# A change to a kernel

A Trainium2 kernel in raw Bass. Each change is traced through the code before it is run; then its result is given, and at the end why.

## The inputs

From the reference program:

~~~python
D_MODEL = 1024
BATCH = 1
SEQ = 512
DEPTH = 2
N_EVEN = (DEPTH + 1) // 2
N_ODD = DEPTH // 2
A_HEADS = 8
HEAD_DIM = 64
A_WIDTH = A_HEADS * HEAD_DIM
ATTN_BLOCK = 128
B_WIDTH = D_MODEL // 2
B_BLOCKS = 8
B_BLOCK_DIM = B_WIDTH // B_BLOCKS
CONV_WIDTH = 4
RG_C = 8.0
IN_AB = 3 * A_WIDTH + A_HEADS + 2 * B_WIDTH
C_WIDTH = 2 * D_MODEL
C_GROUPS = 8
C_GROUP_DIM = C_WIDTH // C_GROUPS
C_CHUNK = 128
MEM_LEN = 256
X_HEADS = 4
X_HEAD_DIM = D_MODEL // X_HEADS
N_GROUPS = 4
EXPERTS_PER_GROUP = 8
N_EXPERTS = N_GROUPS * EXPERTS_PER_GROUP
TOP_K = 2
D_EXPERT = D_MODEL // 2
EPS = 1e-6
kernel_name = "hybrid_fox_rglru_gmlp_hmoe"
~~~

The reference program's inputs, by name, type and shape:

~~~text
x: float32 [1, 512, 1024]
mem: float32 [1, 256, 1024]
norm_mix: float32 [2, 1024]
norm_cross: float32 [2, 1024]
norm_mem: float32 [2, 1024]
norm_ffn: float32 [2, 1024]
ab_w_in: float32 [1, 1024, 2568]
ab_f_bias: float32 [1, 8]
ab_q_gain: float32 [1, 64]
ab_k_gain: float32 [1, 64]
ab_conv_w: float32 [1, 4, 512]
ab_conv_b: float32 [1, 512]
ab_wa: float32 [1, 8, 64, 64]
ab_ba: float32 [1, 512]
ab_wx: float32 [1, 8, 64, 64]
ab_bx: float32 [1, 512]
ab_lambda: float32 [1, 512]
ab_w_out: float32 [1, 1024, 1024]
c_w_in: float32 [1, 1024, 4096]
c_b_in: float32 [1, 4096]
c_v_gain: float32 [1, 2048]
c_w_s: float32 [1, 8, 128, 128]
c_b_s: float32 [1, 8, 128]
c_w_out: float32 [1, 2048, 1024]
x_wq: float32 [2, 1024, 1024]
x_wkv: float32 [2, 1024, 2048]
x_wo: float32 [2, 1024, 1024]
x_q_gain: float32 [2, 256]
x_k_gain: float32 [2, 256]
moe_wg: float32 [2, 1024, 4]
moe_bg: float32 [2, 4]
moe_we: float32 [2, 1024, 32]
moe_be: float32 [2, 32]
moe_w_gate: float32 [2, 32, 1024, 512]
moe_w_up: float32 [2, 32, 1024, 512]
moe_w_down: float32 [2, 32, 512, 1024]
~~~

## The kernel

This version passes the check below. Parts that the changes do not touch are left out, as marked.

~~~python
from contextlib import ExitStack
import concourse.bass as bass
from concourse import mybir
F32 = mybir.dt.float32
F32R = mybir.dt.float32r
U32 = mybir.dt.uint32
I32 = mybir.dt.int32
ACT = mybir.ActivationFunctionType
ALU = mybir.AluOpType
AX = mybir.AxisListType
P = 128
D = 1024
KD = D // P
T = 512
TM = T // P
MEM = 256
MM = MEM // P
LAYERS = 2
# ... lines 19 to 29 left out
C_GROUPS, C_DIM = 8, 256
GROUPS, PER_GROUP = 4, 8
EXPERTS = GROUPS * PER_GROUP
FE = 512
KF = FE // P
SLOTS = 64
# ... lines 36 to 38 left out
PAIRS = EXPERTS // 2
BATCHES = PAIRS // 2
STAGES = 6
OVER = 26
# ... lines 43 to 55 stand in the diff
THIN = (KD - 1) * 2 * ROUTES + ROUTES + P
STEPS = 4
def dense_plan():
    plan, unit = {}, 0
    for layer in range(LAYERS):
        dense = ([("in", 10), ("out", 4)] if layer % 2 == 0 else [("cin", 16), ("cout", 8)])
        for name, units in dense + [("kv", 6), ("xq", 4), ("kv3", 2), ("xo", 4)]:
            plan[name, layer] = (unit, units)
            unit += units
        plan["moe", layer] = (unit, EXPERTS * 6)
        unit += EXPERTS * 6
    return plan
PLAN = dense_plan()
def filled(b):
    return SLOTS if b < 2 else CAP
def by_expert(ap, n):
    return ap.rearrange("p (e s) -> p e s", s=SLOTS)[:, :, 0:n]
def ring_plan():
    where, nth, last, prev, loads = {}, {}, {}, {}, [0] * (MOE_RING + 1)
    for (name, layer), (u0, n) in PLAN.items():
        if name == "moe":
            for s in range(RING, MOE_RING + 1):
                last.pop(s, None)
        for unit in range(u0, u0 + n):
# ... lines 80 to 86 stand in the diff
    return where, nth, prev
SLOT, NTH_LOAD, USED_BY = ring_plan()
STEP0 = {}
# ... lines 90 to 159 left out
def program(nc, A, out):
    ctx = ExitStack()
    with ctx:
# ... lines 163 to 169 left out
        def sb(name, shape, dt=F32, over=None, skip=0):
            if over is None:
                off = at[0]
                at[0] += -(-width(shape) // 32) * 32
            else:
                off = spot[over][0] + skip
                assert skip + width(shape) <= spot[over][1], (name, over)
            spot[name] = (off, width(shape))
            return nc.alloc_sbuf_tensor_at(name, shape, dt, offset=off)
# ... lines 179 to 181 left out
        ring = sb("ring", [P, RING, UNIT])
# ... lines 183 to 185 left out
        slot6 = sb("slot6", [P, UNIT], over="split_buf")
        acts = sb("acts", [P, 8192])
        ah = sb("ah", [P, KD, T], F32R, over="acts")
        al = sb("al", [P, KD, T], F32R, over="acts", skip=16384)
        nat = sb("nat", [P, 2, D])
        slot7 = sb("slot7", [P, UNIT], over="nat")
        gain = sb("gain", [P, 2, D])
        slot8 = sb("slot8", [P, UNIT], over="gain")
        ident = sb("ident", [P, P])
        before = sb("before", [P, P], F32R)
# ... lines 196 to 199 left out
        iota = sb("iota", [P, SLOTS])
        ids = sb("ids", [P, EXPERTS])
        fold = sb("fold", [2 * ROUTES, ROUTES])
# ... lines 203 to 208 stand in the diff
        mean, vnorm, rnorm, epsn = (norms[:, j, :, :] for j in range(4))
        gcols = sb("gcols", [P, 3 * LAYERS * KD])
        rx = sb("rx", [P, TM])
        xms = sb("xms", [P, 2, TM])
        xrs = sb("xrs", [P, TM])
        grow = sb("grow", [P, LAYERS, KD])
# ... lines 215 to 218 left out
        slot9 = sb("slot9", [P, UNIT], over="work")
        extra = sb("extra", [P, 16384])
# ... lines 221 to 245 left out
        E = 1024
# ... lines 247 to 273 left out
        uT = sb("uT", [P, 16, T], over="extra", skip=32 * E)
        gh = sb("gh", [P, 16, T], F32R, over="acts")
# ... lines 276 to 282 stand in the diff
        mem = sb("mem", [P, MM, D], over="nat")
        mem_junk = sb("mem_junk", [P, D], over="wblk")
# ... lines 285 to 291 left out
        ptX = [sb(f"ptX{h}", [P, MM, T], over="extra", skip=4 * h * E) for h in range(2)]
        lg = sb("lg", [P, TM, 36], over="extra", skip=20 * E)
# ... lines 294 to 318 left out
        yh = sb("yh", [P, D], F32R, over="acts", skip=0)
        yl = sb("yl", [P, D], F32R, over="acts", skip=4 * E)
        selT = sb("selT", [P, 2, T], F32R, over="acts", skip=8 * E)
        selr = sb("selr", [P, 2, T], over="acts", skip=8 * E)
        rank_src = sb("rank_src", [P, TM, P], over="acts", skip=8 * E)
        weight_src = sb("weight_src", [P, TM, P], over="acts", skip=10 * E)
# ... lines 325 to 327 left out
        rank_rows = sb("rank_rows", [P, T], over="extra", skip=30 * E)
        scale_rows = sb("scale_rows", [P, T], over="thin_w")
# ... lines 330 to 341 stand in the diff
        ps = ctx.enter_context(nc.psum_tensor("ps", [P, 8, 512], F32))
        ring_full = [sem(f"ring_full{i}") for i in range(MOE_RING + 1)]
        wh_ready, wl_ready, w_used = sem("wh_ready"), sem("wl_ready"), sem("w_used")
        acc_done = sem("acc_done")
# ... lines 346 to 358 left out
        S = {n: sem(n) for n in (
            "small_loaded0 small_loaded1 small_loaded2 small_hi small_lo "
            "f_z f_e f_ln negc_ready v_ready xb_ready sp_e sp_ln xc_ready rg_sig rg_l rg_exp rg_var "
            "rg_sqrt rec_ready rec_hi rec_lo gate_ready "
# ... lines 363 to 369 stand in the diff
        over_step = [sem(f"over_step{l}") for l in range(LAYERS)]
        chain, achain, pchain = sem("dve_chain"), sem("act_chain"), sem("pool_chain")
        settled = sem("settled")
        block = ctx.enter_context(nc.Block())
        x_in = A["x"].rearrange("b (m p) d -> p (b m) d", p=P)
        x_out = out.rearrange("b (m p) d -> p (b m) d", p=P)
        mem_in = A["mem"].rearrange("b (m p) d -> p (b m) d", p=P)
# ... lines 377 to 395 left out
        def expert_unit(l, q, j):
            stage, p = divmod(j, 2)
            if stage < 4:
                w = A["moe_w_gate" if stage < 2 else "moe_w_up"]
                src = w[l][bass.ds(q * 2 + p, 1)].rearrange("a (p k) f -> p (a k) f", p=P)
                return src[:, 4 * (stage % 2):4 * (stage % 2) + 4], 512
            src = A["moe_w_down"][l][bass.ds(q * 2 + p, 1)].rearrange("a (p k) f -> p (a k) f", p=P)
            return src[:, 2 * (stage - 4):2 * (stage - 4) + 2], 1024
        def units_before(unit):
            dense = sum(min(max(unit - u, 0), n) for (name, _), (u, n) in PLAN.items() if name != "moe")
# ... lines 406 to 412 stand in the diff
        def by_row(v):
            return v.rearrange("p (c k) -> p k c", k=KD)
# ... lines 415 to 426 left out
        def first_bank(name):
            return 4 * HALF[name] + (TURN_BANK[name[:2]][name[2]] if name[:2] in TURN_BANK else 0)
        def round_done(eng, name):
            if name[0] in DENSE:
                eng.wait_ge(w_used, first_step(*name) + steps_of(name[0]))
            else:
                eng.wait_ge(acc_done, PLAIN[name] + 1)
            return first_bank(name)
        def took(name):
            return taken[HALF[name]]
        def wait_taken(eng, name):
            eng.wait_ge(taken[HALF[name]], NTH[name] + 1)
# ... lines 439 to 452 left out
        def split_hi(act, pos, upto):
            for t in range(pos, upto):
                unit, s = unit_of_step(t)
# ... lines 456 to 458 left out
                if s == 0:
                    act.wait_ge(ring_full[SLOT[unit]], 16 * NTH_LOAD[unit])
                after(act, w_used, t - STAGE + 1)
                act.activation(wh[:, t % STAGE, :], ring[:, SLOT[unit], 512 * s:512 * (s + 1)],
                               ACT.Copy, **({} if g is None else dict(scale=g))).then_inc(wh_ready, 1)
            return max(pos, upto)
        def split_lo(dve, pos, upto):
            for t in range(pos, upto):
                unit, s = unit_of_step(t)
# ... lines 468 to 496 left out
        def _(sp):
            def free_slot(unit, l):
# ... lines 499 to 505 left out
                elif SLOT[unit] == RING:
                    sp.wait_ge(w_used, STEPS * units_before(unit)[0])
                elif SLOT[unit] == RING + 1:
                    sp.wait_ge(acc_done, PLAIN["nmem", l, MM - 1] + 1)
                    sp.wait_ge(squares, nats_upto("mem", l))
                elif SLOT[unit] == RING + 2:
                    sp.wait_ge(S["rec_ready"], 4)
                elif SLOT[unit] == RING + 3:
# ... lines 514 to 520 stand in the diff
                src, cols = dense_unit(name, l, u - PLAN[name, l][0])
                sp.dma_start(slot(u, cols), src).then_inc(ring_full[SLOT[u]], 16)
            sp.dma_start(x[:, 0, :], x_in[:, 0, :]).then_inc(x_loaded[0], 16)
# ... lines 524 to 526 left out
            for (name, l), (u0, n) in PLAN.items():
# ... lines 528 to 531 left out
                for q in range(PAIRS):
                    for j in range(2 * STAGES):
# ... lines 534 to 536 left out
                        sp.dma_start(slot(u, cols), src).then_inc(ring_full[SLOT[u]], 16)
# ... lines 538 to 541 left out
                with sp.If(n > CAP):
                    with sp.Fori(1, PASSES) as c:
                        with sp.If(n > c * CAP):
                            sp.wait_ge(stage_used, STAGES * PAIRS * (l + 1))
                            with sp.Fori(0, PAIRS) as e:
                                for part, k in enumerate((0, 10, 12)):
                                    sp.wait_ge(over_step[l], c * (OVER * PAIRS) + e * OVER + (1 - OVER * PAIRS + k))
                                    for j in range(4):
                                        src, cols = expert_unit(l, e, 4 * part + j)
                                        sp.dma_start(slot(u0 + OVER_AT[j], cols), src).then_inc(over_full[l], 16)
# ... lines 552 to 555 left out
            for m in range(TM):
                sp.wait_ge(S["half_out"], TM * (LAYERS - 1) + m + 1)
# ... lines 558 to 560 left out
        def _(pe):
# ... lines 562 to 596 left out
            def idle_products(bank, n):
                for _ in range(n):
                    pe.matmul(ps[:, bank, :].rearrange("p (a n) -> p a n", n=P), identr[:, :],
                              identr[:, :].unsqueeze(1).to_broadcast([P, TM, P]), start=True, stop=True)
# ... lines 601 to 603 left out
            def norm_T(kind, l, tiles):
                for m in tiles:
# ... lines 606 to 622 left out
                    mm.then_inc(acc_done, 1)
# ... lines 624 to 636 left out
            def thin_f(l):
# ... lines 638 to 646 left out
                norm_row(l, b + 1).then_inc(acc_done, 1)
            def x_turn(l, c, m):
                n = 2 * TM * l
                if c == 0:
                    pe.wait_ge(S["x_half"], TM * l + m + 1)
                else:
                    pe.wait_ge(res_added, TM * (2 * l + 1) + m + 1)
                    pe.wait_ge(S["xt_lo"], n + (TM if m < 3 else TM + 1))
# ... lines 655 to 657 left out
                mm.then_inc(S["xt_turned"], 1)
# ... lines 659 to 662 left out
            def routing(l):
                n = 2 * TM * l
                def products(c, low, tiles):
                    pe.wait_ge(S["xt_lo"] if low else S["xt_hi"], n + TM * c + tiles[1])
# ... lines 667 to 672 left out
                pe.wait_ge(S["xt_lo"], n + TM)
# ... lines 674 to 681 left out
                products(1, 1, (2, 4)).then_inc(acc_done, 1)
                b = begin(("logits", l, 0))
                for m in range(TM):
                    if m < TM - 1:
                        pe.wait_ge(S["lg_copied"], (TM - 1) * l + m + 1)
# ... lines 687 to 695 stand in the diff
                for m in range(1, TM):
                    mm = pe.matmul(ps[:, b, m * EXPERTS:TM * EXPERTS], ones[:, :], flat[:, 0:(TM - m) * EXPERTS],
                                   start=False, stop=(m == TM - 1))
                mm.then_inc(acc_done, 1)
                b = begin(("total", l, 0))
# ... lines 701 to 707 stand in the diff
                    pe.wait_ge(S["negc_ready"], 1)
                    for j in range(TM):
                        mm = pe.transpose(ps[:, b, j * A_HEADS:(j + 1) * A_HEADS], negc[:, j * P:(j + 1) * P],
                                          ident[0:A_HEADS, 0:A_HEADS])
                    mm.then_inc(acc_done, 1)
                def heads_turn(name, src, n):
                    b = begin((name, l, 0))
                    pe.wait_ge(heads_ready, n)
                    for g in range(A_PAIRS):
                        for m in range(TM):
                            mm = pe.transpose(ps[:, b + g, m * P:(m + 1) * P], src[:, m, g * P:(g + 1) * P], ident[:, :])
                    mm.then_inc(acc_done, 1)
                def row_of(h):
                    return identr[:, h:h + 1].to_broadcast([P, P])
                def tops(r):
                    def run():
# ... lines 724 to 739 left out
                        mm.then_inc(acc_done, 1)
                    return run
                def m_turn():
# ... lines 743 to 747 left out
                    mm.then_inc(acc_done, 1)
# ... lines 749 to 784 left out
                for g in range(2):
# ... lines 786 to 788 left out
                    mm.then_inc(acc_done, 1)
# ... lines 790 to 803 left out
            def gmlp(l):
                pe.wait_ge(S["y_added"], TM * PAIRS * l)
                def row():
                    b = begin(("rrow", l, 0))
                    norm_row(l, b).then_inc(acc_done, 1)
# ... lines 809 to 814 left out
                def spatial(r):
                    def run():
                        if r == 0:
                            begin(("mix", l, 0))
                            pe.wait_ge(S["v_scaled"], TM)
                            pe.wait_ge(S["wsT_ready"], 1)
# ... lines 821 to 836 left out
            def cross(l):
# ... lines 838 to 842 left out
                def k_turn(r):
                    def run():
# ... lines 845 to 850 left out
                        mm.then_inc(acc_done, 1)
# ... lines 852 to 975 left out
            def experts(l):
                u0 = PLAN["moe", l][0]
                q0, b0 = PAIRS * l, BATCHES * l
                for side in range(2):
                    half_taken(pe, ("total", l, 0), side)
                def unit(q, stage, p):
                    return u0 + 2 * STAGES * q + 2 * stage + p
                def loaded(q, stage):
                    for p in range(2):
                        u = unit(q, stage, p)
                        pe.wait_ge(ring_full[SLOT[u]], 16 * NTH_LOAD[u])
                    return lambda p: slot(unit(q, stage, p), 512 if stage < 4 else 1024)
                def do_gather(b, block, bank):
                    if block == 0:
                        pe.wait_ge(S["oh_ready"], b0 + b + 1)
                    if bank == GATHER:
                        after(pe, S["xg_ready"], 4 * (b0 + b) + block)
                        if b == 1 and block == 0:
                            pe.wait_ge(S["rows_ready"], 3 * (l + 1))
                    gather(b, bank, block).then_inc(S["x_gathered"], 1)
                def first_gathers():
                    pe.wait_ge(S["xn_hi"], 2 * TM * (l + 1))
# ... lines 998 to 1005 left out
                    for m in range(TM):
                        if m < TM - 1:
                            pe.wait_ge(S["oh_tile"], (TM - 1) * l + m + 1)
                        else:
                            pe.wait_ge(S["oh_ready"], b0 + 1)
                        for block in range(4):
                            add_half(xnh, False, m, block)
                    pe.wait_ge(S["xn_low"], 2 * (l + 1))
                    for blocks in ((0, 1), (2, 3)):
                        for m in range(TM):
                            pe.wait_ge(S["xn_lo"], 6 * l + 3 + m)
                            for block in blocks:
                                mm = add_half(xnl, True, m, block)
                                if m == TM - 1:
                                    mm.then_inc(S["x_gathered"], 1)
                def turn_rows():
                    pe.wait_ge(S["rows_src"], l + 1)
                    for bank, src in ((ROW_BANKS[0], rank_src), (ROW_BANKS[1], weight_src), (ROW_BANKS[2], scale_src)):
                        for m in range(TM):
                            mm = pe.transpose(ps[:, bank, m * P:(m + 1) * P], src[:, m, :], ident[:, :])
# ... lines 1026 to 1033 stand in the diff
                            pe.wait_ge(S["y_split"], 2 * (q0 + q) + half + 1)
                            mm = mix_half(q, 0, bank, half)
                    else:
# ... lines 1037 to 1040 left out
                def do_hidden(q, bank, part):
                    if bank == GATE:
                        pe.wait_ge(S["xg_ready"], 4 * (b0 + q // 2) + 2 * part + 2)
                        if part == 0:
# ... lines 1045 to 1051 stand in the diff
                    if part == 0:
                        pe.wait_ge(S["hT_ready"], q0 + q + 1)
                        after(pe, S["y_added"], 4 * (q0 + q) - 1)
# ... lines 1055 to 1062 left out
                def last_mix(q):
                    pe.wait_ge(S["selT_ready"], q0 + q + 1)
# ... lines 1065 to 1072 left out
                def pair(q):
# ... lines 1074 to 1076 left out
                        do_hidden(q, GATE, 0)
                    if q == 0:
                        all_taken(pe, ("nmix", l + 1, 0))
# ... lines 1080 to 1092 stand in the diff
                    if q:
                        do_mix(q - 1, 2, Y)
                    pe.wait_ge(S["h_ready"], q0 + q + 1)
                    after(pe, S["hT_ready"], q0 + q)
                    hidden_T().then_inc(S["hT_done"], 1)
                    if q:
                        do_mix(q - 1, 3, MIX)
# ... lines 1100 to 1105 left out
                    if more:
                        do_gather(b + 1, 2 * (q % 2) + 1, GATHER)
                    else:
# ... lines 1109 to 1114 stand in the diff
                pe.wait_ge(S["tab_ready"], l + 1)
                n = pe.value_load(mosti[0:1, 0:1], min_val=0, max_val=T)
                pair(PAIRS - 1)
                with pe.If(n > CAP):
                    pe.wait_ge(S["y_added"], TM * PAIRS * (l + 1))
                    with pe.Fori(1, PASSES) as c:
                        with pe.If(n > c * CAP):
                            with pe.Fori(0, PAIRS) as e:
# ... lines 1123 to 1139 left out
                                hidden_in(GATE, 0, 0, 1, lambda p: slot(u0 + OVER_AT[2 + p], 512)).then_inc(over_step[l], 1)
# ... lines 1141 to 1143 left out
                                hidden_in(UP, 0, 0, 1, lambda p: slot(u0 + OVER_AT[2 + p], 512)).then_inc(over_step[l], 1)
# ... lines 1145 to 1149 left out
                                down(1, lambda p: slot(u0 + OVER_AT[2 + p], 1024)).then_inc(over_step[l], 1)
                                for m in range(TM):
                                    pe.wait_ge(over_step[l], at_(18 + 2 * m))
                                    mix(0, m, MIX).then_inc(over_step[l], 1)
# ... lines 1154 to 1174 left out
        def _(act):
# ... lines 1176 to 1202 left out
            def tile_hi(name, dst, m, kts, k0=0):
                b = round_done(act, name)
                src = ps[:, b:b + -(-kts // 4), :].rearrange("p a (k n) -> p (a k) n", n=P)
                act.activation(dst[:, k0:k0 + kts, m * P:(m + 1) * P], src, ACT.Copy).then_inc(hi_ready, 1)
# ... lines 1207 to 1232 left out
            def fox(l, square):
# ... lines 1234 to 1247 left out
                def c_keys():
                    b = round_done(act, ("cT", l, 0))
                    act.activation(ckey[:, :], ps[:, b, 0:TM * A_HEADS], ACT.Copy).then_inc(took(("cT", l, 0)), 1)
# ... lines 1251 to 1254 left out
                def q_out():
# ... lines 1256 to 1260 left out
                    act.activation(negcr[0:A_HEADS, :], negc[:, :], ACT.Copy).then_inc(S["c_rows"], 1)
# ... lines 1262 to 1276 left out
                act.activation(negm[0:A_HEADS, :], ps[0:A_HEADS, b, :], ACT.Copy).then_inc(took(("mT", l, 0)), 1)
# ... lines 1278 to 1307 left out
                def output_hi(g):
                    act.wait_ge(S["fo_copied"], g + 1)
                    act.activation(ah[:, g, :], ov[:, g % 2, :], ACT.Copy).then_inc(S["fo_hi"], 1)
                def rec_his():
                    act.wait_ge(S["fo_done"], A_PAIRS - 1)
                    for m in range(4):
                        act.wait_ge(S["rec_ready"], m + 1)
                        act.activation(ah[:, 4 + m, :], gbT[:, m, :], ACT.Copy).then_inc(S["rec_hi"], 1)
# ... lines 1316 to 1327 left out
            def gmlp(l, square):
# ... lines 1329 to 1350 left out
                def gated_hi(*kts):
                    def run():
                        for kt in kts:
                            act.wait_ge(S["gt_ready"], kt + 1)
                            act.activation(gh[:, kt, :], gt[:, kt % 2, :], ACT.Copy).then_inc(S["gt_hi"], 1)
# ... lines 1356 to 1362 left out
            def cross(l):
# ... lines 1364 to 1394 left out
                def copies(n):
# ... lines 1396 to 1399 left out
                    act.activation(ptX[h % 2][:, :, i * P:(i + 1) * P],
                                   ps[:, PT_BANK[n % 2], 0:MEM].rearrange("p (j n) -> p j n", n=P),
                                   ACT.Copy).then_inc(S["pt_copied"], 1)
                def output_hi(h, part):
                    act.wait_ge(S["o_done"], h0 + h + 1)
                    act.activation(ah[:, 2 * h + part, :], ps[:, O_BANK + part, :], ACT.Copy).then_inc(S["o_hi"], 1)
# ... lines 1406 to 1421 left out
                def square(c, m):
                    after(act, S["half_squares"], n + TM * c + m)
                    act.activation(half_junk[:, :], x[:, m, 512 * c:512 * (c + 1)], ACT.Square, scale=float(D) ** -0.5,
                                   accum_out=xms[:, c, m:m + 1]).then_inc(S["half_squares"], 1)
                def high(c, m):
                    act.wait_ge(S["xt_turned"], n + TM * c + m + 1)
                    bank = m if c == 0 else m % 3
                    act.activation(ah[:, 4 * c:4 * c + 4, m * P:(m + 1) * P],
                                   ps[:, bank, :].rearrange("p (k n) -> p k n", n=P), ACT.Copy).then_inc(S["xt_hi"], 1)
                for m in range(TM):
                    act.wait_ge(S["x_half"], TM * l + m + 1)
# ... lines 1433 to 1446 left out
            def xn_high(c, m):
                act.activation(half_row(xnh[:, m, :], c), half_by_row(x[:, m, :], c), ACT.Copy).then_inc(S["xn_hi"], 1)
            def small_hi(l):
                act.wait_ge(S["small_scaled"], l + 1)
                act.activation(thin_view(0), wsmall[:, :, :], ACT.Copy).then_inc(S["small_hi"], 1)
            def silu():
                return act.activation(sg[:, :], ps[:, GATE, :], ACT.Silu, scale=wcol[:, 1:2])
            def hidden_copy():
                return act.activation(hT[:, :, :], ps[:, TURN, :].rearrange("p (k n) -> p k n", n=P), ACT.Copy)
            def results_hi():
                return act.activation(yh[:, :], ps[:, Y:Y + 2, :].rearrange("p a n -> p (a n)"), ACT.Copy)
            def result_hi(half):
                return act.activation(yh[:, 512 * half:512 * (half + 1)], ps[:, Y + half, :], ACT.Copy)
            def experts(l):
# ... lines 1461 to 1466 stand in the diff
                act.activation(ex[:, :, :], ed[:, :, :], ACT.Exp).then_inc(S["e_exp"], 1)
                def gathered(b, block, bank):
                    act.wait_ge(S["x_gathered"], 4 * (b0 + b) + block + 1)
                    for kk in range(2):
                        k = 2 * block + kk
                        n = filled(b)
                        ins = act.activation(by_expert(xg[:, b % 2, k, :], n), by_expert(ps[:, bank, kk * 256:(kk + 1) * 256], n),
                                             ACT.Copy, scale=grow[:, l, k:k + 1])
                    ins.then_inc(S["xg_ready"], 1)
                def pair(q):
                    b = q // 2
                    more = b + 1 < BATCHES
                    act.wait_ge(stage_used, STAGES * (q0 + q) + 2)
# ... lines 1480 to 1489 stand in the diff
                    after(act, stage_used, STAGES * (q0 + q))
                    hidden_copy().then_inc(S["hT_ready"], 1)
                    after(act, S["mixed"], 4 * (q0 + q))
                    if q + 1 == PAIRS:
                        if l + 1 < LAYERS:
# ... lines 1495 to 1548 left out
            for m in range(TM):
                act.wait_ge(S["y_added"], TM * (PAIRS * LAYERS - 1) + m + 1)
# ... lines 1551 to 1553 left out
        def _(dve):
# ... lines 1555 to 1569 left out
            def norm(kind, l):
                if l == 0:
                    dve.wait_ge(S["gains_turned"], 1)
                    dve.tensor_copy(gcols[:, 0:LAYERS * KD], ps[:, 7, 0:LAYERS * KD]).then_inc(S["gains_ready"], 1)
# ... lines 1574 to 1853 left out
            def cross(l):
# ... lines 1855 to 1906 left out
                def small_scale():
                    dve.wait_ge(S[f"small_loaded{l + 1}"], 32)
                    dve.tensor_tensor(wsmall[:, :, :], wsmall[:, :, :],
                                      gcol[:, l, :].unsqueeze(2).to_broadcast([P, KD, ROUTES]), ALU.mult)\
                       .then_inc(S["small_scaled"], 1)
                def half_added():
                    b = round_done(dve, ("xo", l, 0))
                    for m in range(TM):
                        dve.tensor_tensor(x[:, m, 0:512], ps[:, b + m, :], x[:, m, 0:512], ALU.add).then_inc(S["x_half"], 1)
                    dve.engine_nop().then_inc(took(("xo", l, 0)), 1)
                def low(c, m):
                    dve.wait_ge(S["xt_hi"], 2 * TM * l + TM * c + m + 1)
                    bank = m if c == 0 else m % 3
                    dve.tensor_tensor(al[:, 4 * c:4 * c + 4, m * P:(m + 1) * P],
                                      ps[:, bank, :].rearrange("p (k n) -> p k n", n=P),
                                      ah[:, 4 * c:4 * c + 4, m * P:(m + 1) * P].bitcast(F32), ALU.subtract)\
                       .then_inc(S["xt_lo"], 1)
# ... lines 1924 to 1936 left out
                b = round_done(dve, ("route", l, 0)) + 3
                for m in range(TM):
                    ins = dve.tensor_copy(lgT[:, m * P:(m + 1) * P], ps[0:2 * ROUTES, b, m * P:(m + 1) * P])
                    ins.then_inc(S["lg_copied"] if m < TM - 1 else took(("route", l, 0)), 1)
            def tb(j):
                return tab[:, :, :, j].rearrange("p e m -> p m e")
            def small_lo(l):
                dve.wait_ge(S["small_hi"], l + 2)
                dve.tensor_tensor(thin_view(1), wsmall[:, :, :], thin_view(0).bitcast(F32), ALU.subtract)\
# ... lines 1946 to 1953 stand in the diff
                ins.then_inc(took(("logits", l, 0)), 1)
                wait_taken(dve, ("logits", l, 0))
                four = [P, TM, GROUPS]
                link(dve.tensor_reduce(gmax[:, :], lg[:, :, 0:GROUPS], AX.X, ALU.max))
                link(dve.tensor_tensor(gbest[:, :, :], lg[:, :, 0:GROUPS], gmax[:, :].unsqueeze(2).to_broadcast(four),
# ... lines 1959 to 1983 left out
                dve.scalar_tensor_tensor(out=tb(0), in0=ps[:, b, 0:TM * EXPERTS].rearrange("p (m e) -> p m e", e=EXPERTS),
                                         scalar=1.0, in1=cnt[:, :, :].bitcast(F32), op0=ALU.add, op1=ALU.mult)\
                   .then_inc(took(("rank", l, 0)), 1)
                wait_taken(dve, ("rank", l, 0))
# ... lines 1988 to 2010 left out
            def row_sources():
# ... lines 2012 to 2016 left out
                dve.tensor_copy(scale_src[:, :, :], xrs[:, :].unsqueeze(2).to_broadcast([P, TM, P])).then_inc(S["rows_src"], 1)
            def rows_out(l):
                for i, rows in enumerate((rank_rows, weight_rows, scale_rows)):
                    dve.wait_ge(S["rows_turned"], 3 * l + i + 1)
                    ins = dve.tensor_copy(rows[:, :], ps[:, ROW_BANKS[i], :])
                    ins.then_inc(S["rows_ready"], 1)
                dve.wait_ge(S["rows_ready"], 3 * (l + 1))
# ... lines 2024 to 2049 left out
            def xn_lo(l, c, m):
                dve.wait_ge(S["xn_hi"], 2 * TM * l + TM * c + m + 1)
                dve.tensor_tensor(half_row(xnl[:, m, :], c), half_by_row(x[:, m, :], c), half_row(xnh[:, m, :], c).bitcast(F32),
                                  ALU.subtract).then_inc(S["xn_lo"], 1)
            def experts(l):
                q0, b0 = PAIRS * l, BATCHES * l
                def columns(b):
                    after(dve, S["x_gathered"], 4 * (b0 + b - 1))
                    if b == 0:
                        for m in range(TM):
# ... lines 2060 to 2062 left out
                            ins.then_inc(S["oh_tile"] if m < TM - 1 else S["oh_ready"], 1)
                        return
                    four = [P, TM, 4, SLOTS]
                    dve.tensor_tensor(oh[:, b % 2, :, :].rearrange("p m (e s) -> p m e s", s=SLOTS),
                                      iota[:, :].unsqueeze(1).unsqueeze(1).to_broadcast(four),
                                      tab[:, 4 * b:4 * b + 4, :, 0:1].rearrange("p e m o -> p m e o").to_broadcast(four),
                                      ALU.is_equal).then_inc(S["oh_ready"], 1)
                def slot_rows(q):
# ... lines 2071 to 2077 left out
                    dve.scalar_tensor_tensor(out=wtmp[:, :], in0=rows, scalar=number, in1=scale_rows[:, :], op0=ALU.is_equal,
                                             op1=ALU.mult, accum_out=wcol[:, 1:2]).then_inc(S["wcol_ready"], 1)
                    dve.wait_ge(S["wcol_ready"], q0 + q + 1)
                    dve.tensor_scalar(selT[:, q % 2, :], rows, number, None, ALU.is_equal).then_inc(S["selT_ready"], 1)
# ... lines 2082 to 2084 left out
                def hide(q):
                    dve.wait_ge(stage_used, STAGES * (q0 + q) + 4)
                    dve.wait_ge(S["silu_done"], q0 + q + 1)
                    dve.wait_ge(S["wcol_ready"], q0 + q + 1)
# ... lines 2089 to 2134 left out
                with dve.If(n > CAP):
                    split_table()
                    with dve.Fori(1, PASSES) as c:
                        with dve.If(n > c * CAP):
                            dve.tensor_scalar(iotac[:, :], iotac[:, :], float(CAP), None, ALU.add)
                            dve.drain()
                            with dve.Fori(0, PAIRS) as e:
# ... lines 2142 to 2159 left out
                                for m in range(TM):
                                    dve.wait_ge(over_step[l], at_(19 + 2 * m))
                                    add(m, MIX).then_inc(over_step[l], 1)
# ... lines 2163 to 2174 left out
        def _(pool):
# ... lines 2176 to 2180 left out
            pool.dma_start(wsmall[:, :, 0:A_HEADS], kcols(A["ab_w_in"][0], 3 * A_W, A_HEADS)).then_inc(S["small_loaded0"], 16)
            link(pool.memset(halfp[:, :], -0.5))
            link(pool.memset(ident[:, :], 0.0))
            link(pool.affine_select(out=ident[:, :], in_=ident[:, :], compare_op=ALU.not_equal, fill=1.0, base=0,
                               pattern=[[-1, P]], channel_multiplier=1))
            pool.engine_nop().then_inc(consts_ready, 1)
            powers, nsq = [0], [0]
            def xn_low(l, c, m):
                pool.wait_ge(S["xn_hi"], 2 * TM * l + TM * c + m + 1)
                pool.tensor_tensor(half_row(xnl[:, m, :], c), half_by_row(x[:, m, :], c), half_row(xnh[:, m, :], c).bitcast(F32),
                                   ALU.subtract).then_inc(S["xn_low"], 1)
# ... lines 2192 to 2210 left out
            def constants():
# ... lines 2212 to 2215 left out
                link(pool.affine_select(out=causal[:, :], in_=causal[:, :].bitcast(F32), compare_op=ALU.is_ge, fill=-BIG, base=0,
                                        pattern=[[-1, P]], channel_multiplier=1))
                link(pool.affine_select(out=before[:, :], in_=ones[:, :].bitcast(F32), compare_op=ALU.is_ge, fill=0.0, base=-1,
                                        pattern=[[1, P]], channel_multiplier=-1))
# ... lines 2220 to 2230 left out
            pool.dma_start(small[:, 0:PACKED], A["packed"]).then_inc(params, 16)
# ... lines 2232 to 2234 left out
            pool.dma_start(grow[:, :, :], A["norm_ffn"].rearrange("l (p k) -> p l k", k=KD)).then_inc(params, 16)
            for l in range(LAYERS):
# ... lines 2237 to 2250 left out
                else:
                    round_done(pool, ("nmix", l, TM - 1))
                    pool.dma_start(vbias[:, :], row_bcast(A["c_b_in"][0, C_W:2 * C_W], C_W)).then_inc(S["vbias_loaded"], 16)
                    pool.dma_start(bs[:, :, :], A["c_b_s"][0].rearrange("(a g) t -> a g t", a=1)
                                   .to_broadcast([P, C_GROUPS, P])).then_inc(S["bs_loaded"], 16)
# ... lines 2256 to 2269 left out
                pool.wait_ge(S["o_copied"], 2 * X_HEADS * (l + 1))
                pool.dma_start(wsmall[:, :, 0:GROUPS], A["moe_wg"][l].rearrange("(k p) n -> p k n", p=P))\
# ... lines 2272 to 2277 stand in the diff
                    xn_low(l, 0, m)
                for m in range(TM):
# ... lines 2280 to 2292 stand in the diff
    import numpy as np
    a = {n: np.asarray(inputs[n]) for n in inputs}
# ... lines 2295 to 2329 left out
~~~

## The check

Each version is built for the chip and then run in the instruction-level simulator with its race detector on. The run must end, and the outputs must be finite and agree with the reference within bounds. A version can fail by a data race, a semaphore race, a deadlock, NaN or inf, wrong values, a read of memory that it has not written, or a refusal by the build. The simulator fills memory that was never written with NaN and refuses most reads of bytes that still belong to an earlier tile. The race detector takes semaphore waits and drains, with what follows from them, as order. Queue order serves between TensorE's matmuls and transposes, except in the row-tile case below; on another engine it does not order a compute instruction's write after an earlier compute instruction's read, whatever the distance. It also counts as data races, when nothing orders them, two engines on one PSUM bank and 32-partition quadrant, reads included; two matmuls from different row tiles of one tiling mode into one bank and quadrant; and two Pool instructions in which different Q7 cores both read or both write the same 16 partitions, the cores being counted from each operand's start partition. A wait on an engine's compute instruction covers its earlier compute instructions. Most reads of SBUF or PSUM bytes last written under another tensor's name are refused, padding included.

## Change 1, to the kernel above

~~~diff
--- before.py
+++ after.py
@@ -43,13 +43,15 @@
 GATE, UP, TURN, Y, GATHER, MIX, SEL = 0, 1, 2, 3, 5, 6, 5
 FIRST_BANKS = (GATHER, Y, MIX + 1, TURN)
 ROW_BANKS = (GATHER, Y, Y + 1)
+WS_BANKS = (1, 6)
 LAST_MIX = ((6, 7, 5, 1), (2, 4, 3, 0))
 RING = 6
-MOE_RING = 11
-MOE_ORDER = (0, 1, 2, 3, 4, 5, 8, 6, 7, 9, 10)
-AHEAD = 4
+MOE_RING = 12
+MOE_ORDER = (0, 1, 2, 3, 4, 5, 6, 8, 7, 9, 10, 11)
+AHEAD = 0
+ONCE_AT = 11
 ONCE = MOE_RING
-OVER_AT = (0, 1, 2, 3)
+OVER_AT = (1, 2, 3, 4)
 UNIT = 2048
 STAGE = 3
 ROUTES = GROUPS + EXPERTS
@@ -80,7 +82,7 @@
             s = (unit + AHEAD * layer) % RING
             if name == "moe":
                 i = unit - u0
-                s = ONCE if i == MOE_RING else MOE_ORDER[(i - (i > MOE_RING)) % MOE_RING]
+                s = ONCE if i == ONCE_AT else MOE_ORDER[(i - (i > ONCE_AT)) % MOE_RING]
                 s = (u0 + AHEAD * layer + s) % RING if s < RING else s
             loads[s] += 1
             where[unit], nth[unit], prev[unit], last[s] = s, loads[s], last.get(s), unit
@@ -203,6 +205,7 @@
         halfp = sb("halfp", [P, 32])
         columns_of = sb("columns_of", [P, 8])
         onecol, slot_no = columns_of[:, 0:1], columns_of[:, 1:3]
+        wcol = columns_of[:, 4:6]
         ss = sb("ss", [P, 32])
         rstd = sb("rstd", [P, 32])
         norms = sb("norms", [P, 4, 3, TM])
@@ -276,7 +279,7 @@
         gl = sb("gl", [P, 16, T], F32R, over="extra", skip=32 * E)
         vbias = sb("vbias", [P, 2048], over="nat")
         wsT = sb("wsT", [P, C_GROUPS, P], over="wblk")
-        wsn = sb("wsn", [P, C_GROUPS, P], over="acts", skip=28 * E)
+        wsn = sb("wsn", [P, C_GROUPS, P], over="extra", skip=28 * 1024)
         bs = sb("bs", [P, C_GROUPS, P], over="work", skip=4096)
         gt = sb("gt", [P, 2, T], over="work")
         vjunk = sb("vjunk", [P, T], over="extra", skip=36 * E)
@@ -330,12 +333,12 @@
         oh = sb("oh", [P, 2, TM, 4 * SLOTS], F32R, over="acts", skip=12 * E)
         sg = sb("sg", [P, FE], over="acts", skip=20 * E)
         hh = sb("hh", [P, FE], over="acts", skip=22 * E)
-        hT = sb("hT", [P, KF, 2 * SLOTS], over="acts", skip=24 * E)
-        tabw = sb("tabw", [P, EXPERTS, TM, 4], F32R, over="extra", skip=28 * E)
-        wcol = sb("wcol", [P, 2], over="acts", skip=26 * E)
+        hT = sb("hT", [P, KF, 2 * SLOTS], over="extra", skip=28 * E)
+        tabw = sb("tabw", [P, EXPERTS, TM, 4], F32R, over="nat")
         iotac = sb("iotac", [P, SLOTS], over="extra", skip=10 * E)
         slot10 = sb("slot10", [P, UNIT], over="extra")
-        slot11 = sb("slot11", [P, UNIT], over="acts")
+        slot11 = sb("slot11", [P, UNIT], over="acts", skip=24 * E)
+        once = sb("once", [P, UNIT], over="acts")
         lgT = sb("lgT", [2 * ROUTES, T], over="extra", skip=12 * E)
         xnl = sb("xnl", [P, TM, D], F32R, over="extra", skip=32 * E)
         xnh = sb("xnh", [P, TM, D], F32R, over="extra", skip=48 * E)
@@ -363,7 +366,7 @@
             "rows_clear c_rows fs_done fe_done fo_done fo_copied fo_ready fo_hi fo_lo q_turned q_out s_done mx_done p_done pn_done pt_done pt_copied o_done o_hi o_copied "
             "gains_loaded gains_loaded2 gains_turned gains_ready f_scaled k_rounded k_copied gb_scaled u_scaled u_out blocks_loaded mem_loaded spatial_done v_pre v_out vbias_loaded bs_loaded v_scaled ws_loaded ws_masked ws_turned wsT_ready gt_ready gt_hi gt_lo "
             "g_sub g_exp e_sub e_exp cnt_ready tab_ready "
-            "small_scaled x_half xt_turned xt_hi xt_lo half_squares x_rstd xn_hi xn_lo xn_low lg_copied oh_tile oh_ready x_gathered xg_ready rows_src rows_turned rows_ready selT_ready wcol_ready silu_done "
+            "small_scaled x_half xt_turned xt_hi xt_lo half_squares x_rstd xn_hi xn_lo xn_low lg_copied oh_tile oh_ready x_gathered xg_ready rows_src rows_turned rows_ready selT_ready wcol_ready silu_done logit_tile "
             "h_ready hT_done hT_ready yh_ready y_split mixed y_added half_down half_mixed half_out"
         ).split()}
         over_full = [sem(f"over_full{l}") for l in range(LAYERS)]
@@ -406,7 +409,7 @@
             return dense, unit - dense
         def slot(unit, cols):
             s = SLOT[unit]
-            mine = ring[:, s, :] if s < RING else (slot6, slot7, slot8, slot9, slot10, slot11)[s - RING][:, :]
+            mine = ring[:, s, :] if s < RING else (slot6, slot7, slot8, slot9, slot10, slot11, once)[s - RING][:, :]
             return mine.rearrange("p (k n) -> p k n", n=cols)
         def thin_view(part):
             return thin_w[:, 0:KD * 2 * ROUTES].rearrange("p (k n) -> p k n", n=2 * ROUTES)[:, :, part * ROUTES:(part + 1) * ROUTES]
@@ -514,7 +517,7 @@
                     sp.wait_ge(S["pt_done"], N_ITEMS * (l + 1))
                 elif SLOT[unit] == RING + 4:
                     sp.wait_ge(S["o_done"], X_HEADS * (l + 1))
-                elif SLOT[unit] == ONCE:
+                elif SLOT[unit] in (RING + 5, ONCE):
                     sp.wait_ge(acc_done, PLAIN["route", l, 0] + 1)
             def load_dense(name, l, u):
                 free_slot(u, l)
@@ -687,9 +690,14 @@
                     else:
                         wait_taken(pe, ("route", l, 0))
                     mm = pe.matmul(ps[:, b, m * P:m * P + ROUTES], lgT[:, m * P:(m + 1) * P], fold[:, :], start=True, stop=True)
-                mm.then_inc(acc_done, 1)
+                    mm.then_inc(S["logit_tile"] if m < TM - 1 else acc_done, 1)
                 b = begin(("rank", l, 0))
-                idle_products(b + 2, 19)
+                if l + 1 < LAYERS:
+                    pe.wait_ge(S["ws_masked"], 1)
+                    for g in range(C_GROUPS):
+                        mm = pe.transpose(ps[:, WS_BANKS[g // 4], (g % 4) * P:(g % 4 + 1) * P], wsn[:, g, :], ident[:, :])
+                    mm.then_inc(S["ws_turned"], 1)
+                idle_products(b + 2, 15 if l + 1 < LAYERS else 19)
                 pe.wait_ge(S["cnt_ready"], l + 1)
                 flat = cnt[:, :, :].rearrange("p m e -> p (m e)")
                 mm = pe.matmul(ps[:, b, 0:TM * EXPERTS], before[:, :], flat, start=True, stop=False)
@@ -701,7 +709,7 @@
                 for m in range(TM):
                     mm = pe.matmul(ps[:, b, 0:EXPERTS], ones[:, :], cnt[:, m, :], start=(m == 0), stop=(m == TM - 1))
                 mm.then_inc(acc_done, 1)
-                idle_products(first_bank(("rank", l, 0)) + 2, 5)
+                idle_products(first_bank(("rank", l, 0)) + 2, 3)
             def fox(l):
                 def c_turn():
                     b = begin(("cT", l, 0))
@@ -1026,8 +1034,6 @@
                         mm.then_inc(S["rows_turned"], 1)
                 def do_mix(q, m, bank):
                     if m == 0:
-                        if q == 0 and l + 1 < LAYERS:
-                            pe.wait_ge(S["wsT_ready"], 1)
                         pe.wait_ge(S["selT_ready"], q0 + q + 1)
                         after(pe, S["y_added"], 4 * (q0 + q))
                         for half in range(2):
@@ -1045,7 +1051,6 @@
                             after(pe, S["silu_done"], q0 + q)
                     elif part == 0:
                         after(pe, S["h_ready"], q0 + q)
-                        pe.wait_ge(S["wcol_ready"], q0 + q + 1)
                     w = loaded(q, 2 * bank + part)
                     hidden_in(bank, q // 2, q % 2, part, w).then_inc(stage_used, 1)
                 def do_down(q, part):
@@ -1080,13 +1085,6 @@
                         turn_rows()
                     do_hidden(q, GATE, 1)
                     do_hidden(q, UP, 0)
-                    if q == 0 and l + 1 < LAYERS:
-                        pe.wait_ge(S["selT_ready"], q0 + 1)
-                        pe.wait_ge(S["ws_masked"], 1)
-                        pe.wait_ge(S["xg_ready"], 4 * b0 + 4)
-                        for g in range(C_GROUPS):
-                            mm = pe.transpose(ps[:, MIX + g // 4, (g % 4) * P:(g % 4 + 1) * P], wsn[:, g, :], ident[:, :])
-                        mm.then_inc(S["ws_turned"], 1)
                     do_hidden(q, UP, 1)
                     if more:
                         do_gather(b + 1, 2 * (q % 2), GATHER)
@@ -1109,6 +1107,8 @@
                         do_hidden(q + 1, GATE, 0)
                     do_mix(q, 0, MIX)
                     do_mix(q, 1, Y)
+                if l + 1 < LAYERS:
+                    pe.wait_ge(S["wsT_ready"], 2)
                 first_gathers()
                 for q in range(PAIRS - 1):
                     pair(q)
@@ -1461,6 +1461,11 @@
                 q0, b0 = PAIRS * l, BATCHES * l
                 for m in range(TM):
                     xn_high(1, m)
+                if l + 1 < LAYERS:
+                    act.wait_ge(S["ws_turned"], 1)
+                    for j, bank in enumerate(WS_BANKS):
+                        act.activation(wsT[:, 4 * j:4 * j + 4, :], ps[:, bank, :].rearrange("p (g n) -> p g n", n=P),
+                                       ACT.Copy).then_inc(S["wsT_ready"], 1)
                 act.wait_ge(S["g_sub"], l + 1)
                 act.activation(gee[:, :, :], ge[:, :, :], ACT.Exp).then_inc(S["g_exp"], 1)
                 act.wait_ge(S["e_sub"], l + 1)
@@ -1480,10 +1485,6 @@
                     act.wait_ge(S["wcol_ready"], q0 + q + 1)
                     after(act, S["h_ready"], q0 + q)
                     silu().then_inc(S["silu_done"], 1)
-                    if q == 0 and l + 1 < LAYERS:
-                        act.wait_ge(S["ws_turned"], 1)
-                        act.activation(wsT[:, :, :], ps[:, MIX:MIX + 2, :].rearrange("p a (g n) -> p (a g) n", n=P),
-                                       ACT.Copy).then_inc(S["wsT_ready"], 1)
                     if more:
                         gathered(b + 1, 2 * (q % 2), GATHER)
                     act.wait_ge(S["hT_done"], q0 + q + 1)
@@ -1946,8 +1947,12 @@
                    .then_inc(S["small_lo"], 1)
             def route(l):
                 dve.tensor_copy(iotac[:, :], iota[:, :])
-                b = round_done(dve, ("logits", l, 0))
                 for m in range(TM):
+                    if m < TM - 1:
+                        b = first_bank(("logits", l, 0))
+                        dve.wait_ge(S["logit_tile"], (TM - 1) * l + m + 1)
+                    else:
+                        b = round_done(dve, ("logits", l, 0))
                     dve.wait_ge(S["x_rstd"], TM * l + m + 1)
                     ins = dve.scalar_tensor_tensor(out=lg[:, m, :], in0=ps[:, b, m * P:m * P + ROUTES], scalar=xrs[:, m:m + 1],
                                                    in1=rbias[:, l, :], op0=ALU.mult, op1=ALU.add)
@@ -2272,6 +2277,11 @@
                     .then_inc(S[f"small_loaded{l + 1}"], 16)
                 pool.dma_start(wsmall[:, :, GROUPS:36], A["moe_we"][l].rearrange("(k p) n -> p k n", p=P))\
                     .then_inc(S[f"small_loaded{l + 1}"], 16)
+                if l + 1 < LAYERS:
+                    pool.dma_start(wsn[:, :, :], A["c_w_s"][0].rearrange("g t s -> t g s")).then_inc(S["ws_loaded"], 16)
+                    pool.wait_ge(S["ws_loaded"], 16)
+                    pool.affine_select(out=wsn[:, :, :], in_=wsn[:, :, :], compare_op=ALU.is_ge, fill=0.0, base=0,
+                                       pattern=[[0, C_GROUPS], [-1, P]], channel_multiplier=1).then_inc(S["ws_masked"], 1)
                 pool.wait_ge(S["half_squares"], 2 * TM * l + TM)
                 link(pool.tensor_scalar(xms[:, 0, :], xms[:, 0, :], EPS, None, ALU.add))
                 for m in range(2, TM):
@@ -2280,13 +2290,6 @@
                     pool.wait_ge(S["half_squares"], 2 * TM * l + TM + m + 1)
                     link(pool.tensor_tensor(xrs[:, m:m + 1], xms[:, 0, m:m + 1], xms[:, 1, m:m + 1], ALU.add))
                     pool.tensor_tensor(xrs[:, m:m + 1], xrs[:, m:m + 1], halfp[:, 0:1], ALU.pow).then_inc(S["x_rstd"], 1)
-                if l + 1 < LAYERS:
-                    wait_taken(pool, ("route", l, 0))
-                    pool.dma_start(wsn[:, :, :], A["c_w_s"][0].rearrange("g t s -> t g s")).then_inc(S["ws_loaded"], 16)
-                    pool.wait_ge(S["ws_loaded"], 16)
-                    pool.wait_ge(S["wcol_ready"], 1)
-                    pool.affine_select(out=wsn[:, :, :], in_=wsn[:, :, :], compare_op=ALU.is_ge, fill=0.0, base=0,
-                                       pattern=[[0, C_GROUPS], [-1, P]], channel_multiplier=1).then_inc(S["ws_masked"], 1)
 _BIG = ["x", "mem", "norm_mix", "norm_cross", "norm_mem", "norm_ffn", "ab_w_in", "ab_w_out", "c_w_in", "c_b_in",
         "c_w_s", "c_b_s", "c_w_out", "x_wq", "x_wkv", "x_wo", "moe_wg", "moe_we", "moe_w_gate", "moe_w_up", "moe_w_down"]
 def layout(inputs):
~~~

### Trace

1. The hunks.
- Constants: `WS_BANKS = (1, 6)`; `MOE_RING` 12, `AHEAD` 0, `ONCE_AT` 11, `OVER_AT` 1..4.
- `ring_plan`: uses `ONCE_AT`.
- `wcol` moves to `columns_of[:, 4:6]`.
- `wsn` moves to `extra`+28672.
- `hT` to `extra`+28E, `tabw` over `nat`, `slot11` to `acts`+24E, new `once` at `acts`+0.
- New semaphore `logit_tile`.
- `slot()` gains `once`; `free_slot` treats slots 11 and 12 alike.
- PE `routing`: per-tile `logit_tile` increments; `wsn` transposes into banks 1, 6; idle counts 15 and 3.
- PE `experts`: waits on `wsT_ready` 1 and `wcol_ready` removed, transposes removed, `wsT_ready` 2 wait added.
- ACT: two `wsT` copies at the top of `experts`; old copy removed.
- DVE `route`: per-tile waits.
- Pool: `wsn` load and mask move earlier.

2. The logits round, writer side. The loop writes `ps[:, b, m * P:m * P + ROUTES]` for m = 0..3, with one `b = begin(("logits", l, 0))`. `ROUTES = GROUPS + EXPERTS` = 36. The outputs are columns 0:36, 128:164, 256:292 and 384:420 of one bank, partitions 0..127 since `lgT[:, m * P:(m + 1) * P]` has 128 columns: all four quadrants. For l = 0, tiles 0, 1, 2 raise `logit_tile` to 1, 2, 3 and tile 3 raises `acc_done`. For l = 1 the values are 4, 5, 6.

3. Reader side. Before the change DVE called `round_done(dve, ("logits", l, 0))` once, which waits `acc_done` and so follows all four matmuls. Now trip m = 0 waits `logit_tile` ≥ 3l+1 and `x_rstd` ≥ 4l+1, then reads `ps[:, b, 0:36]` with `b = first_bank(("logits", l, 0))`, the bank that `round_done` also returns. The counts agree: m = 1 waits 3l+2, m = 2 waits 3l+3, m = 3 waits `acc_done`. Each read follows its own producer.

4. Is the DVE read of tile 0 ordered with the PE write of tile 1 into the same bank? The matmul for m = 1 waits `lg_copied` ≥ 3l+2, m = 2 waits 3l+3, m = 3 runs `wait_taken(pe, ("route", l, 0))`. These are raised by the `lgT` copies, `ins.then_inc(S["lg_copied"] if m < TM - 1 else took(("route", l, 0)), 1)`. DVE executes those copies before `route`. So these waits put no PE write after a read of `lg`'s source. The first increment on the reads is `ins.then_inc(took(("logits", l, 0)), 1)`, after the loop.

5. The opposite direction: does the read of tile 0 follow matmuls 1..3 by another path? The only other wait in the trip is `x_rstd`, from Pool. The Pool chain waits `half_squares`, `xn_hi`, `o_copied`, `ws_loaded`; in the printed lines none comes from the logits matmuls. Pool's `wait_taken(pool, ("route", l, 0))` stood after `x_rstd` and is removed. `x_rstd` therefore carries nothing about matmuls 1..3. `logit_tile` ≥ 1 covers matmul 0 and earlier PE work only. The read of columns 0:36 and the write of columns 128:164 are unordered, on one bank and the same four quadrants. The Trainium skill, "PSUM — Partial Sum Buffer", states that a TensorE write and a VectorE read on one bank and quadrant collide even at disjoint columns, and the check counts that pair as a data race. The same holds for read 1 against writes 2, 3 and read 2 against write 3. This is a fault in layer 0, independent of schedule for a detector that goes by waits.

6. The earlier moved access: Pool's DMA into `wsn`, `extra` bytes 28672..32768 (8×128×4 = 4096). It follows `pool.wait_ge(S["o_copied"], 2 * X_HEADS * (l + 1))`, value 8 for l = 0. Printed tenants of `extra` include `ptX` 0..8E, `lgT` 12E..14E, `lg` from 20E, `rank_rows` 30E..32E, `xnl` from 32E; others are left out. The cross-attention tenants of 28E..32E are left out. `rank_rows` overlaps the upper half of `wsn`: `rows_out` waits `rows_turned`, raised by PE transposes later than the `wsn` transposes, so that write follows the reads. `hT` at 28E..30E is written by `hidden_copy` after `hT_done`, also later on PE. `ws_loaded` 16 orders the mask after the load, `ws_masked` 1 orders the transposes after the mask.

7. Deadlock around `ws_masked`? The PE waits for it after the logits matmuls. Pool raises it after `o_copied` and its own DMA, with the `wcol_ready` wait dropped, so nothing later than the logits round is needed. ACT waits `ws_turned` after `xn_high(1, m)` and before `g_sub`; PE raises it before waiting `cnt_ready`. The order is acyclic. `wsT_ready` reaches 2 from two copies, once, matching `pe.wait_ge(S["wsT_ready"], 2)`; `gmlp` waits for 1, already covered by that wait.

8. Banks 1 and 6 during routing. PE writes them after `begin(("rank", l, 0))`; ACT reads them while PE runs `idle_products(b + 2, ...)`, rank and total rounds and DVE reads the logits bank. `HALF` and `TURN_BANK` are left out, so the bank numbers cannot be formed. If rounds start at 0 or 4, rank at 0 gives idle bank 2 and no overlap with 1 or 6; rank at 4 would give idle bank 6. This stays open, and any fault here comes after the logits matmuls on PE and is also a race. The destination `wsT` lies over `wblk`, whose last users are left out.

9. The ring plan. i = 0..10 take `MOE_ORDER[0..10]` = 0..5, 6, 8, 7, 9, 10; i = 11 takes `ONCE` = 12; i = 12 takes `MOE_ORDER[11]` = 11; i = 13 wraps to 0. `loads` and `ring_full` have 13 entries, and the tuple in `slot()` has 7 entries for s = 6..12. `slot11` spans `acts` 24E..32E: 24576 + 8192 = 32768, equal to the width of `acts`, so the assertion holds. `hh` ends at 24E; `hT`, `wcol`, `wsn` have left that range. `once` spans 0..8E, the old place of `slot11`, shared with `yh`, `yl`. Both first loads wait the route round's `acc_done`, after the PE reads of `ah` and `al`.

10. Remaining moves. `wcol` columns 4:6 are disjoint from 0:1 and 1:3, inside the 8 columns; the `slot_rows` write precedes `silu` through `wcol_ready`. `tabw` (2048 bytes) fits `nat`, now shared with `slot7`; its use in `split_table` is left out and lies under `If(n > CAP)`. `OVER_AT` units u0+1..4 map to ring slots below 6. The removed `wcol_ready` wait in `do_hidden` guarded UP, bank 1; the DVE lines that may have used it are left out. All of these run after routing.

11. Weighing. The build checks that can be formed hold, and no cycle appears in steps 3 and 7. The fault of steps 4 and 5 rests on printed lines: DVE reads the logits bank after `logit_tile` 1 while PE still has three unordered writes to that bank. It is met in layer 0's routing, before the open points of steps 8 and 10. The `wsn` load of step 6 is earlier, and a fault there would most likely be a race too. The version is expected to fail by a PSUM bank data race.

Verdict before the run: it fails with a data race (chance of passing: 6 in 100).

### Result

The version failed with a data race.

~~~text
PsumBankConflict: PSUM bank conflict (core 0): DVE READ(ps) and the earlier PE WRITE(ps) both use PSUM bank 4, partitions 0-31, and nothing orders them: the earlier instruction is PE instruction #1875 and engine DVE is only synchronized with PE instructions through #1873.
Prior Instruction I-3529 :  PE Matmult wait:S[lg_copied]>=3 out=[dt.float32@ps_set+2304:[[4096, 128], [1, 36]]] in=[dt.float32@fold_70_set:[[36, 72], [1, 36]], dt.float32@lgT_192_set+256:[[512, 72], [1, 128]]] start_tensor_calc=True stop_tensor_calc=True tile_size=(128, 128) tile_position=(0, 0)  update:S[logit_tile]++1
Current Instruction I-13532 : DVE TensorScalarPtr wait:S[x_rstd]>=1 out=[dt.float32@lg_146_set:[[144, 128], [1, 36]]] in=[dt.float32@ps_set+2048:[[4096, 128], [1, 36]], dt.float32@xrs_79_set:[[4, 128], [1, 1]], dt.float32@small_87_set+91:[[163, 128], [1, 36]]] op0=AluOpType.mult reverse0=False op1=AluOpType.add reverse1=False apply_transpose=False is_tensor_scalar_addr=False is_scalar_tensor_tensor=True is_tensor_tensor_scan=False negate_second_output=False 
~~~

## Trying a fix

Step 5 found it. DVE's tile 0 read (`ps_set+2048`, `x_rstd` ≥ 1) is synchronized through PE #1873; PE #1875 is the tile 2 matmul (`ps_set+2304`, `lg_copied` ≥ 3), also in bank 4. Each tile needs its own bank; `WS_BANKS` must then leave 6.

~~~diff
--- before.py
+++ after.py
@@ -44,5 +44,5 @@
 FIRST_BANKS = (GATHER, Y, MIX + 1, TURN)
 ROW_BANKS = (GATHER, Y, Y + 1)
-WS_BANKS = (1, 6)
+WS_BANKS = (1, 3)
 LAST_MIX = ((6, 7, 5, 1), (2, 4, 3, 0))
 RING = 6
@@ -690,5 +690,5 @@
                     else:
                         wait_taken(pe, ("route", l, 0))
-                    mm = pe.matmul(ps[:, b, m * P:m * P + ROUTES], lgT[:, m * P:(m + 1) * P], fold[:, :], start=True, stop=True)
+                    mm = pe.matmul(ps[:, b + m, 0:ROUTES], lgT[:, m * P:(m + 1) * P], fold[:, :], start=True, stop=True)
                     mm.then_inc(S["logit_tile"] if m < TM - 1 else acc_done, 1)
                 b = begin(("rank", l, 0))
@@ -1955,5 +1955,5 @@
                         b = round_done(dve, ("logits", l, 0))
                     dve.wait_ge(S["x_rstd"], TM * l + m + 1)
-                    ins = dve.scalar_tensor_tensor(out=lg[:, m, :], in0=ps[:, b, m * P:m * P + ROUTES], scalar=xrs[:, m:m + 1],
+                    ins = dve.scalar_tensor_tensor(out=lg[:, m, :], in0=ps[:, b + m, 0:ROUTES], scalar=xrs[:, m:m + 1],
                                                    in1=rbias[:, l, :], op0=ALU.mult, op1=ALU.add)
                 ins.then_inc(took(("logits", l, 0)), 1)
~~~

Tiles 0 to 3 now use banks 4 to 7, so each DVE read meets only the matmul it waits for. The transposes use banks 1 and 3; bank 3's `lgT` copies are covered by the `route` wait, and `first_gathers` follows `wsT_ready` 2. The risks are a left-out user of banks 5 to 7 and a later fault in the moved `tabw`, `hT` or ring slots, which the first message could have hidden. Passing is likelier than not. Chance of passing: 72 in 100.

The patched version passed the check.

The run confirms the cure: within the round each read shares its bank only with the matmul it waits for, and the per-tile start stays, at the price of four banks for the round. That these are banks 4 to 7 in layer 1 too, and that the `lgT` copies read bank 3, rests on the left-out `HALF`. Separate banks are not the only cure, so "needs" was too strong: the old wait for `acc_done` would order every read too, at the loss of the per-tile start. The moved `WS_BANKS` was not tested alone, so the need for it is not proven. The patched version was not run on a chip.

## Why change 1 failed

The rule is the check's: two engines on one PSUM bank and quadrant race unless ordered, whatever the columns. Before the change, `round_done(dve, ("logits", l, 0))` waited for `acc_done`, after all four matmuls, so it protected every read. The Trainium skill, "PSUM — Partial Sum Buffer", agrees: such an overlap raises `PSUM_COLLISION`, so on a chip the read could return wrong data when the two overlap (not run).

The trace in hindsight. Step 5 decided it: the pair that the message names, read 0 against write 2, lies within that step's "matmuls 1..3". Step 8 left the round starts open because `HALF` was left out; the message settles the logits bank of layer 0 as 4. Whether banks 1 and 6 were safe in the failing version was not shown, since the patched version uses 1 and 3. Steps 6 and 10 rested on left-out tenants and DVE lines; the patched version keeps those placements and the removed `wcol_ready` wait, and it passed the check. Whether that run entered the branch under `If(n > CAP)`, where step 10 places the left-out use of `tabw`, is not shown.

To carry over. When a wait for a whole matmul round is split into per-tile waits so that a reader starts early, check whether the tiles share a PSUM bank and quadrant: the later matmuls then conflict with the early read even at disjoint columns, unless something else orders them.
